# A change to a kernel

A Trainium2 kernel in Tile. Each change is traced through the code before it is run; then its result is given, and at the end why.

## The inputs

From the reference program:

~~~python
D_MODEL = 1024
BATCH = 1
SEQ = 1024
DEPTH = 1
DEC_BATCH = 8
DEC_SEQ = 4
PAST_LEN = 2048
PAGE_SIZE = 128
SSM_WIDTH = D_MODEL // 2
SSM_GROUP = 16
N_SSM_GROUPS = SSM_WIDTH // SSM_GROUP
SSM_STATE = 64
SSM_BLOCK = 128
HEAD_DIM = 64
ATTN_WIDTH = D_MODEL - SSM_WIDTH
N_HEADS = ATTN_WIDTH // HEAD_DIM
N_KV_HEADS = 2
GQA_GROUP = N_HEADS // N_KV_HEADS
Q_WIDTH = N_HEADS * HEAD_DIM
KV_WIDTH = N_KV_HEADS * HEAD_DIM
WINDOW = 128
ROPE_THETA = 500000.0
ROPE_DIM = HEAD_DIM // 4
N_MEM = 256
MEM_HEADS = 4
MEM_HEAD_DIM = D_MODEL // MEM_HEADS
D_FF = 2816
RMS_EPS = 1e-6
IN_WIDTH = SSM_WIDTH + Q_WIDTH + 2 * KV_WIDTH
NEG_INF = -1e30
kernel_name = "hymba_s5_swa_sink_macaron_memory_step"
_first_inputs = setup_inputs
_narrow_inputs = setup_inputs
~~~

The reference program's inputs, by name, type and shape:

~~~text
x_prompt: float32 [1, 1024, 1024]
x_sample: float32 [8, 4, 1024]
state_ssm_re: float32 [8, 32, 64]
state_ssm_im: float32 [8, 32, 64]
cache_swa_k: float32 [8, 128, 2, 64]
cache_swa_v: float32 [8, 128, 2, 64]
cache_mem_k: float32 [8, 256, 4, 256]
cache_mem_v: float32 [8, 256, 4, 256]
mem_prompt: float32 [1, 256, 1024]
ffn1_pre_g: float32 [1024]
ffn1_w_gate: float32 [1024, 2816]
ffn1_w_up: float32 [1024, 2816]
ffn1_w_down: float32 [2816, 1024]
ffn1_post_g: float32 [1024]
mix_pre_g: float32 [1024]
w_in: float32 [1024, 1280]
ssm_a_re: float32 [32, 64]
ssm_a_im: float32 [32, 64]
ssm_log_step: float32 [32]
ssm_b_re: float32 [32, 64, 16]
ssm_b_im: float32 [32, 64, 16]
ssm_c_re: float32 [32, 16, 64]
ssm_c_im: float32 [32, 16, 64]
ssm_d: float32 [512]
ssm_w_glu: float32 [512, 512]
ssm_b_glu: float32 [512]
attn_sinks: float32 [8]
ssm_out_g: float32 [512]
attn_out_g: float32 [512]
w_out: float32 [1024, 1024]
mix_post_g: float32 [1024]
mem_norm_g: float32 [1024]
w_mem_q: float32 [1024, 1024]
w_mem_k: float32 [1024, 1024]
w_mem_v: float32 [1024, 1024]
w_mem_o: float32 [1024, 1024]
xa_pre_g: float32 [1024]
xa_post_g: float32 [1024]
ffn2_pre_g: float32 [1024]
ffn2_w_gate: float32 [1024, 2816]
ffn2_w_up: float32 [1024, 2816]
ffn2_w_down: float32 [2816, 1024]
ffn2_post_g: float32 [1024]
~~~

## The kernel

This version passes the check below. Parts that the changes do not touch are left out, as marked.

~~~python
import math
from contextlib import contextmanager
import concourse.bass as bass
import concourse.tile as tile
from concourse import mybir
F32 = mybir.dt.float32
F32R = mybir.dt.float32r
I32 = mybir.dt.int32
AF = mybir.ActivationFunctionType
ALU = mybir.AluOpType
AX = mybir.AxisListType
PSUM = bass.MemoryType.PSUM
NT = 352
NP = 1024
NTOK = 1056
NH = 22
EPS = 1e-6
ORDER = (2, 0, 1)
P_ATT, P_U, P_SSM, P_SWA, P_MEM, P_GLU = 10000, 20000, 0, 15000, 30000, 25000
LAG = (0, 0, 0, 54, 54, 0, 50)
MAGIC = 12582912.0
PASSES = ((0, 0), (0, 1), (1, 0))
G_FFN1_PRE, G_FFN1_POST, G_MIX_PRE, G_MIX_POST, G_XA_PRE, G_XA_POST, G_FFN2_PRE, G_FFN2_POST, G_MEM, G_CAT = range(10)
SP_W, SP_WS, SP_M, SP_C, SP_CS, SP_COS, SP_SIN, SP_N = 0, 64, 192, 320, 464, 592, 720, 848
def decoder_step(tc, a, o, dbg=None, upto=99):
    nc = tc.nc
    v, sc, gp, pe, sy = nc.vector, nc.scalar, nc.gpsimd, nc.tensor, nc.sync
    dbg = dbg or {}
    def pool(name, side):
        return tc.alloc_tile_pool(name=name, bufs=1, side=side, reuse_waits="tile")
    const = pool("const", "left")
    wp = pool("wp", "left")
    sm = pool("sm", "left")
    pbase = tc.alloc_tile_pool(name="pbase", bufs=1, space=PSUM)
    ps = [tc.alloc_tile_pool(name="psum", bufs=1, space=PSUM)]
# ... lines 36 to 38 left out
    def X(t, shape=(128, 8, NT), dtype=F32R):
        return xp[0].tile(list(shape), dtype, name=f"X{t}", tag=f"X{t}", bufs=2)
    def R(tag, shape, bufs=1, dtype=F32, p=None):
        return (p or rp[0]).tile(list(shape), dtype, name=tag, tag=tag, bufs=bufs)
    def K(i):
        return kp_.tile([128, 2816], F32, name=f"K{i}", tag=f"K{i}", bufs=1)
    def K8(i):
        return K(i).rearrange("p (k n) -> p k n", n=NT)
    def Q(n=NT):
        return sm.tile([128, NT], F32, name="q", tag="q", bufs=3)[:, :n]
    def S(n=NT):
        return sm.tile([128, NT], F32, name="sq", tag="sq", bufs=2)[:, :n]
    def tiny(w=8, tag="ti", bufs=12):
        return sm.tile([128, 8], F32, name=tag, tag=tag, bufs=bufs)[:, :w]
    turn = [ps[0]] * 6
    def bank():
        turn.append(turn.pop(0))
        return turn[-1].tile([128, 512], F32, name="mm", tag="mm", bufs=turn.count(turn[-1]))
    def pbank():
        return pbase.tile([128, 512], F32, name="px", tag="px", bufs=2)
    def wbank(tag, bufs=1):
        return ps[0].tile([128, 512], F32, name=tag, tag=tag, bufs=bufs)
    def at(base):
        tc.cur_priority = base
    @contextmanager
    def later(n):
        here = tc.cur_priority
        tc.cur_priority = here + n
        yield
        tc.cur_priority = here
    def cload(p, name, shape):
        t = p.tile(shape, F32, name="c_" + name)
        sy.dma_start(t, a[name])
        return t
    def scratch(name, shape):
        return tc.dram_tile(shape, F32, name=name)
    def dump(name, t):
        if name in dbg:
            sy.dma_start(dbg[name], t)
    def loadw(src):
        raw = wp.tile([128, 1024], F32, name="raw", tag="raw", bufs=2)
        sy.dma_start(raw, src)
        w = wp.tile([128, 2, 1024], F32R, name="w", tag="w", bufs=6)
        sc.activation(w[:, 0], raw, AF.Copy)
        gp.tensor_sub(w[:, 1], raw, w[:, 0].bitcast(F32))
        return w
    def mm3(p, w, col, x, k, first, last, n=NT):
        for i, (wa, xa) in enumerate(PASSES):
            pe.matmul(p, w[:, wa, col:col + 128], x[xa][:, k, :n],
                      start=first and i == 0, stop=last and i == 2)
    def sqsum(chunks, n=NT, eng=v):
        tot = sm.tile([128, NT], F32, name="tot", tag="tot", bufs=2)[:, :n]
        for i, c in enumerate(chunks):
            if i == 0:
                sc.activation(tot, c, AF.Square)
            else:
                q = S(n)
                sc.activation(q, c, AF.Square)
                eng.tensor_add(tot, tot, q)
        return tot
    def rsqrt(ms, y, t):
        v.tensor_scalar(y.bitcast(I32), ms.bitcast(I32), -0.5, float(0x5F1FFFF9), op0=ALU.mult, op1=ALU.add)
        v.scalar_tensor_tensor(t, y, -0.703952253, y, op0=ALU.mult, op1=ALU.mult)
        v.tensor_mul(t, t, ms)
        v.scalar_tensor_tensor(y, t, 0.703952253 * 2.38924456, y, op0=ALU.add, op1=ALU.mult)
        v.tensor_mul(t, y, y)
        v.tensor_mul(t, t, ms)
        v.tensor_scalar(ms, t, 0.375, -1.25, op0=ALU.mult, op1=ALU.add)
        v.tensor_mul(t, t, ms)
        v.scalar_tensor_tensor(y, t, 1.875, y, op0=ALU.add, op1=ALU.mult)
    def rstd(tot, n=NT, factor=1.0, tag="y", bufs=2, lag=0, cols=None, p=None):
        nb = -(-n // 128)
        nb += n % nb != 0
        w = n // nb
        p = pbank() if p is None else p
        with later(lag):
            for m in range(nb):
                pe.matmul(p[:w, m:m + 1], tot[:, m * w:m * w + w], ones[:, 0:1], start=True, stop=True)
        ms, r, t = tiny(nb), tiny(nb) if cols is None else cols, tiny(nb)
        v.tensor_scalar(ms[:w], p[:w, 0:nb], factor, EPS, op0=ALU.mult, op1=ALU.add)
        rsqrt(ms[:w], r[:w], t[:w])
        with later(lag // 2):
            for m in range(nb):
                pe.matmul(p[:, 8 + m * w:8 + m * w + w], r[:w, m:m + 1].to_broadcast([w, 128]), ident[:w, :w],
                          start=True, stop=True)
        y = sm.tile([128, NT], F32, name=tag, tag=tag, bufs=bufs)[:, :n]
        sc.activation(y, p[:, 8:8 + n], AF.Copy)
        return y
    def split(x, hi, lo, lo_eng):
        sc.activation(hi, x, AF.Copy)
        lo_eng.tensor_sub(lo, x, hi.bitcast(F32))
    def gain(i, k):
        return gains[:, i * 8 + k:i * 8 + k + 1]
    def normed(x, gi, rs, hi, lo):
        t = Q()
        v.scalar_tensor_tensor(t, x, gi, rs, op0=ALU.mult, op1=ALU.mult)
        split(t, hi, lo, gp)
    def halves(t, h, gi):
        hi, lo = X(t), X(t)
        for k in range(8):
            sc.activation(hi[:, k], h[:, k], AF.Copy, scale=gain(gi, k))
            v.scalar_tensor_tensor(lo[:, k], h[:, k], gain(gi, k), hi[:, k].bitcast(F32),
                                   op0=ALU.mult, op1=ALU.subtract)
        return hi, lo
    def pre_rstd(h, lag=0, eng=v):
        return rstd(sqsum([h[:, k] for k in range(8)], eng=eng), tag="rs", bufs=3, lag=lag)
    def prenorm(t, h, gi):
        return halves(t, h, gi) + (pre_rstd(h),)
    def postnorm(y, gi, resid, alone=False):
        rs = rstd(sqsum([y[:, k] for k in range(8)]))
        for k in range(8):
            v.scalar_tensor_tensor(y[:, k], y[:, k], gain(gi, k), rs, op0=ALU.mult, op1=ALU.mult)
            (v if alone and k % 3 == 2 else gp).tensor_add(y[:, k], resid(k), y[:, k])
    def ffn(xn, wg, wu, wd, order, home, finish, filler, ready=None):
        acc = {}
        def gate_up(w, t, h, j):
            pg, pu = bank(), bank()
            for p, ww in ((pg, w[0]), (pu, w[1])):
                for k in range(8):
                    mm3(p[:, :NT], ww, k * 128, xn[t], k, k == 0, k == 7)
            s, u = R("sg", [128, NT], 2), Q()
            v.tensor_mul(s, pg[:, :NT], xn[t][2])
            sc.activation(s, s, AF.Silu)
            v.tensor_mul(u, pu[:, :NT], xn[t][2])
            v.tensor_mul(s, s, u)
            split(s, h[:, j, 0], h[:, j, 1], v)
        def down(w, t, h, first):
            if first:
                acc[t] = K8(home[t])
            for cs in (range(4), range(4, 8)):
                p = {c: bank() for c in cs}
                for j in range(2):
                    for c in cs:
                        for i, (wa, xa) in enumerate(PASSES):
                            pe.matmul(p[c][:, :NT], w[j][:, wa, c * 128:c * 128 + 128], h[:, j, xa],
                                      start=j == 0 and i == 0, stop=j == 1 and i == 2)
                for c in cs:
                    if first:
                        sc.activation(acc[t][:, c], p[c][:, :NT], AF.Copy)
                    else:
                        v.tensor_add(acc[t][:, c], acc[t][:, c], p[c][:, :NT])
        for g in range(NH // 2):
            if g == 0 and ready:
                ws, ds = ready
            else:
                ws = [(loadw(wg[2 * g + j]), loadw(wu[2 * g + j])) for j in range(2)]
                ds = [loadw(wd[2 * g + j]) for j in range(2)]
            hid = {}
            def gu(t):
                hid[t] = R("hid", [128, 2, 2, NT], 3, F32R)
                for j in range(2):
                    gate_up(ws[j], t, hid[t], j)
                    filler()
            last = g == NH // 2 - 1
            for n in (0, 1, 3, 4, 2, 5) if last else (0, 1, 3, 2, 4, 5):
                what, t = "down" if n > 2 else "gu", order[n % 3]
                if what == "gu":
                    gu(t)
                else:
                    down(ds, t, hid[t], g == 0)
                    if last:
                        finish(t, acc[t])
                    else:
                        filler()
    ident = cload(const, "ident", [128, 128])
    gains = cload(const, "gains", [128, 88])
    ones = const.tile([128, 128], F32, name="ones")
    v.memset(ones, 1.0 / 1024)
    unit = const.tile([128, 128], F32, name="unit")
    v.memset(unit, 1.0)
    rho = const.tile([128, 32], F32, name="rho")
    for gi in (G_FFN1_POST, G_FFN2_POST):
        v.tensor_scalar(gains[:, gi * 8:gi * 8 + 8], gains[:, gi * 8:gi * 8 + 8], 0.5, None, op0=ALU.mult)
    spp = [scratch(f"sp{g}", [128, 2, SP_N]) for g in range(16)]
    spd = [spp[g // 2][:, g % 2] for g in range(32)]
    rd = scratch("rd", [128, 256])
    hd = [[scratch(f"h{i}_{t}", [128, 8, NT]) for t in range(3)] for i in range(3)]
    def memory_kv():
        def half():
            return wp.tile([128, 2, 1024], F32R, name="w", tag="w", bufs=6).rearrange(
                "p a (b n) -> p (a b) n", n=256)
        hi, lo = half(), half()
        tot = sm.tile([128, NT], F32, name="tot", tag="tot", bufs=2)[:, :256]
        for f in range(2):
            raw = wp.tile([128, 1024], F32, name="raw", tag="raw", bufs=2).rearrange("p (k n) -> p k n", n=256)
            sy.dma_start(raw, a["memT"][:, 4 * f:4 * f + 4])
            for i in range(4):
                k = 4 * f + i
                sc.activation(hi[:, k], raw[:, i], AF.Copy, scale=gain(G_MEM, k))
                v.scalar_tensor_tensor(lo[:, k], raw[:, i], gain(G_MEM, k), hi[:, k].bitcast(F32),
                                       op0=ALU.mult, op1=ALU.subtract)
                q = tot if k == 0 else S(256)
                sc.activation(q, raw[:, i], AF.Square)
                if k:
                    v.tensor_add(tot, tot, q)
        x = (hi, lo)
        rc = const.tile([128, 2], F32, name="rc")
        rs = rstd(tot, 256, cols=rc)
        for c in range(8):
            w = loadw(a["w_mem_k"][c])
            p = pbank()
            for k in range(8):
                mm3(p[:, :256], w, k * 128, x, k, k == 0, k == 7, 256)
            q = Q(256)
            v.tensor_mul(q, p[:, :256], rs)
            sc.dma_start(o["pmk"][:, c], q)
        for f in range(4):
            p = [pbank(), pbank()]
            for h in range(2):
                w = loadw(a["w_mem_v"][f, h])
                for i in range(4):
                    k = 4 * h + i
                    for m in range(2):
                        for n, (wa, xa) in enumerate(PASSES):
                            pe.matmul(p[m][:, :256], x[xa][:, k, m * 128:m * 128 + 128],
                                      w[:, wa, i * 256:i * 256 + 256], start=k == 0 and n == 0, stop=k == 7 and n == 2)
            for m in range(2):
                q = Q(256)
                v.tensor_scalar(q, p[m][:, :256], rc[:, m:m + 1], None, op0=ALU.mult)
                sc.dma_start(o["pmv"][:, m, f * 256:f * 256 + 256], q)
    def ssm_prep():
        B = K(3)
        pos = [0]
        def take(n):
            r = B[:, pos[0]:pos[0] + n]
            pos[0] += n
            assert pos[0] <= 2816
            return r
        def tt(out, x, y, op=ALU.mult):
            v.tensor_tensor(out, x, y, op)
        def stt(out, x, s, y, op0, op1):
            v.scalar_tensor_tensor(out, x, s, y, op0=op0, op1=op1)
        def ts(out, x, s1, s2=None, op0=ALU.mult, op1=None):
            if s2 is None:
                v.tensor_scalar(out, x, s1, None, op0=op0)
            else:
                v.tensor_scalar(out, x, s1, s2, op0=op0, op1=op1)
# ... lines 276 to 278 left out
        LR = lre.rearrange("p (g j) -> p g j", j=9)
        LI = lim.rearrange("p (g j) -> p g j", j=9)
        tbc, tbs = take(224), take(224)
        TBC = tbc.rearrange("p (k g) -> p k g", g=32)
        TBS = tbs.rearrange("p (k g) -> p k g", g=32)
        cre, cim = take(32), take(32)
        base = pos[0]
        def exp_(x, w):
            k, r, p, xc = w
            ts(xc, x, -87.0, 88.0, ALU.max, ALU.min)
            ts(k, xc, 1.4426950408889634, MAGIC, ALU.mult, ALU.add)
            ts(k, k, -MAGIC, None, ALU.add)
# ... lines 291 to 299 left out
        def phase1():
            sy.dma_start(par, a["ssm_par"])
            w = [take(32) for _ in range(12)]
            dt = exp_(ls, w[0:4])
# ... lines 304 to 319 left out
            S_ = [(-1) ** i / math.factorial(2 * i + 1) for i in range(8)][::-1]
            C_ = [(-1) ** i / math.factorial(2 * i) for i in range(9)][::-1]
# ... lines 322 to 354 left out
            while m < 8:
                br = LR[:, :, m:m + 1].to_broadcast([128, 32, m])
                bi = LI[:, :, m:m + 1].to_broadcast([128, 32, m])
                xr, xi = LR[:, :, 1:m + 1], LI[:, :, 1:m + 1]
                tt(u[:, :, :m], xr, br)
# ... lines 360 to 382 left out
            s0 = take(512)
            sy.dma_start(s0, a["s0"])
            R = s0[:, :256].rearrange("p (g b) -> p g b", b=8)
            Q = s0[:, 256:].rearrange("p (g b) -> p g b", b=8)
            ts(w[0], LI[:, :, 4], s1)
            tt(R, R, LR[:, :, 4:5].to_broadcast([128, 32, 8]))
            tt(Q, Q, w[0][:, :, None].to_broadcast([128, 32, 8]))
            tt(R, R, Q, ALU.subtract)
            sc.dma_start(rd, s0[:, :256])
        def tables(q):
            pos[0] = base
            C = take(512).rearrange("p (g c) -> p g c", c=128)
            Z = take(512).rearrange("p (g c) -> p g c", c=128)
# ... lines 396 to 399 left out
            for k in range(7):
                m = 1 << k
                bc = TBC[:, k, 4 * q:4 * q + 4][:, :, None].to_broadcast([128, 4, m])
                bs = TBS[:, k, 4 * q:4 * q + 4][:, :, None].to_broadcast([128, 4, m])
                tt(u[:, :, :m], C[:, :, :m], bc)
                tt(w[:, :, :m], Z[:, :, :m], bs)
# ... lines 406 to 412 left out
        def groups(q):
            pos[0] = base
            bc = take(256)
            sy.dma_start(bc, a["ssm_bc"][q])
            B1, B2, C1, C2 = (bc[:, 64 * i:64 * i + 64].rearrange("p (g h) -> p g h", h=16) for i in range(4))
            bb, bb2, t64 = (take(64).rearrange("p (g h) -> p g h", h=16) for _ in range(3))
            gs = slice(4 * q, 4 * q + 4)
            cr = cre[:, gs][:, :, None].to_broadcast([128, 4, 16])
            ci = cim[:, gs][:, :, None].to_broadcast([128, 4, 16])
            ts(B2, B2, s1)
            ts(C1, C1, s1)
# ... lines 424 to 434 left out
            def j3(x, n=9):
                return x.rearrange("p (j h) -> p j h", h=16)[:, :n]
            for i in range(4):
                g = 4 * q + i
                def hb(x, n):
                    return x[:, i][:, None, :].to_broadcast([128, n, 16])
                def jb(x, j0, n):
                    return x[:, g, j0:j0 + n][:, :, None].to_broadcast([128, n, 16])
                tt(j3(t1), hb(C1, 9), jb(LR, 0, 9))
                tt(j3(t2), hb(C2, 9), jb(LI, 0, 9))
# ... lines 445 to 450 left out
                tt(wt, t1[:, :128], t2[:, :128], ALU.subtract)
                yield
                p = pbank()
                pe.transpose(p[:, 0:128], wt, ident)
                sc.activation(w8[:, 0:128], p[:, 0:128], AF.Copy)
                sc.activation(w8[:, 128:192], p[:, 0:64], AF.Copy, scale=-1.0)
                kp = sm.tile([128, 256], F32, name="kp", tag="tot", bufs=2)
                gp.memset(kp[:16, 0:128], 0.0)
                p = pbank()
                pe.matmul(p[:16, 0:128], bb[:, i], clx[:, 0:128], start=True, stop=True)
                sc.activation(kp[:16, 128:256], p[:16, 0:128], AF.Copy)
                kd = scratch(f"kp{g}", [16, 256])
                sc.dma_start(kd, kp[:16])
                src = bass.AP(tensor=kd.tensor, offset=kd.offset + 16, ap=[[16, 8], [256, 16], [1, 128]])
                sc.dma_start(spd[g][:, SP_M:SP_M + 128], src)
                sc.dma_start(spd[g][:, SP_W:SP_W + 192], w8[:, 0:192])
                sc.dma_start(spd[g][:, SP_C:SP_C + 272], cx)
                yield
        for _ in range(11):
            yield
        phase1()
        yield
        for q in range(8):
            tables(q)
            yield
            yield
            yield from groups(q)
    mid, marks = {}, {}
    def load_x(i, src):
        x = K8(i)
        for k in range(0, 8, 2):
            sy.dma_start(x[:, k:k + 2], src[:, k:k + 2])
        return x
    def finish1(t, y):
        marks[t] = tc.cur_priority
        x = load_x(3, a["xT"][t])
        postnorm(y, G_FFN1_POST, lambda k: x[:, k])
        sc.dma_start(hd[0][t], y)
        mid[t] = prenorm(t, y, G_MIX_PRE)
    xn, xr, ws, ds = {}, {}, [], []
    def load_pair(j):
        ws.append((loadw(a["wg1"][j]), loadw(a["wu1"][j])))
# ... lines 493 to 514 left out
    def end():
        for p in (rp[0], kp_, xp[0], ps[0], pmm, pbase, sm, wp, const):
            p.release()
# ... lines 518 to 521 left out
    vT = mp.tile([128, NTOK + 128], F32, name="vT")
    mask = cload(mp, "mask", [128, 256])
    sinks = cload(mp, "sinks", [128, 9])
    qT = mp.tile([128, 4, NTOK], F32, name="qT")
    k2, k0 = K(2), K(0)
# ... lines 527 to 530 left out
    def proj(w, t, p=None):
        p = bank() if p is None else p
        for k in range(8):
            mm3(p[:, :NT], w, k * 128, mid[t], k, k == 0, k == 7)
        return p[:, :NT]
    after = tc.cur_priority
# ... lines 537 to 541 left out
    def rope(x, s, rt):
        v.stream_shuffle(s, x, swap)
        gp.tensor_mul(s, s, rt[:, 1])
        v.tensor_mul(x, x, rt[:, 0])
# ... lines 546 to 576 left out
    ps[0] = tc.alloc_tile_pool(name="psw", bufs=1, space=PSUM)
    base = tc.cur_priority
    at(base + P_ATT)
    def softmax_tail(sct, nh, mx, sk, width):
        nm, den, es = (tiny(8, "ta", 16) for _ in range(3))
        v.tensor_scalar(nm[:, :nh], mx[:, :nh], -1.0, None, op0=ALU.mult)
        for h in range(nh):
            sc.activation(sct[:, h], sct[:, h], AF.Exp, bias=nm[:, h:h + 1], scale=1.0, accum_out=den[:, h:h + 1])
        v.tensor_add(es[:, :nh], sk, nm[:, :nh])
        sc.activation(es[:, :nh], es[:, :nh], AF.Exp)
        v.tensor_add(den[:, :nh], den[:, :nh], es[:, :nh])
        v.reciprocal(den[:, :nh], den[:, :nh])
        for h in range(nh):
            v.tensor_scalar(sct[:, h], sct[:, h], den[:, h:h + 1], None, op0=ALU.mult)
# ... lines 591 to 596 left out
    def scores(b, half):
        k0, w = (b - 1) * 128, 256
# ... lines 599 to 603 left out
        qs = slice(b * 128, b * 128 + 128)
# ... lines 605 to 615 left out
        return b, half, st, k0, w, qs
    def combine(b, half, st, k0, w, qs):
        po = wbank("po")
        nb = w // 128
# ... lines 620 to 633 left out
    def attend(blocks):
        held = None
        for b in blocks:
            for half in range(2):
                now = scores(b, half)
                if held:
                    combine(*held)
                held = now
        combine(*held)
# ... lines 643 to 653 left out
    def L(tag, shape, bufs=1):
        return sp_.tile(list(shape), F32, name=tag, tag=tag, bufs=bufs)
# ... lines 656 to 658 left out
    def ssm():
# ... lines 660 to 663 left out
        U, YT, YS = {}, {}, {}
# ... lines 665 to 690 left out
        def advance(j, pr):
# ... lines 692 to 695 left out
            A = p[:, 0:256].rearrange("p (i c) -> p i c", c=128)
# ... lines 697 to 706 left out
            for i in range(2):
                v.tensor_tensor_scan(z[:, i], rho[:, g0 + i:g0 + i + 1].to_broadcast([128, 128]), x[:, i],
                                     0.0, op0=ALU.mult, op1=ALU.add)
            for q, f in zip(zz, (SP_COS, SP_SIN)):
# ... lines 711 to 713 left out
        def emit(j, pr, sp, zz):
            ug, g0 = U[j], 8 * j + 2 * pr
            if pr == 0:
                YT[j] = L("yt", [128, 8, 8, 16])
                YS[j] = L("ys", [8, 4, 8, 16])
            py = wbank("sy")
            for i in range(2):
                g = g0 + i
                ub = ug[:, 2 * pr + i, 128:136]
                pe.matmul(py[:, 384 + 8 * i:392 + 8 * i], sp[:, i, SP_W:SP_W + 128], ub, start=True, stop=True)
                ys = py[:8, 256 + 64 * i:320 + 64 * i]
                pe.matmul(ys, ub, sp[:, i, SP_M + 64:SP_M + 128], start=True, stop=False)
                pe.matmul(ys, s0[:, g * 8:g * 8 + 8], sp[:, i, SP_C + 16:SP_C + 80], start=False, stop=True)
                Y = py[:, i * 128:i * 128 + 128]
                pe.matmul(Y, ug[:, 2 * pr + i, 0:128], sp[:, i, SP_M:SP_M + 128], start=True, stop=False)
                pe.matmul(Y, zz[0][:, i, 0:128], sp[:, i, SP_C + 16:SP_C + 144], start=False, stop=False)
                pe.matmul(Y, zz[1][:, i, 0:128], sp[:, i, SP_CS:SP_CS + 128], start=False, stop=True)
            gs = slice(2 * pr, 2 * pr + 2)
            sc.activation(YT[j][:, :, gs, :].rearrange("p t g h -> p g t h"),
                          py[:, :256].rearrange("p (g t h) -> p g t h", g=2, h=16), AF.Copy)
            sc.activation(YS[j][:, :, gs, :].rearrange("p t g h -> p g t h"),
                          py[:8, 256:384].rearrange("p (g t h) -> p g t h", g=2, h=16), AF.Copy)
            v.tensor_add(s4g[:, g0:g0 + 2], s4g[:, g0:g0 + 2], py[:, 384:400].rearrange("p (g b) -> p g b", b=8))
            for q in range(2):
                v.tensor_copy(fin[:, q, g0:g0 + 2], zz[q][:, :, 128])
        def spread(j):
            u = uT[j // 2][:, j % 2]
            d = gains[:, 80 + j:81 + j]
            for q in range(2):
                p = wbank("su")
                for i in range(4):
                    pe.transpose(p[:, i * 128:i * 128 + 128],
                                 YT[j][:, 4 * q + i].rearrange("p g h -> p (g h)"), ident)
                uu = u[:, 0:NP].rearrange("p (c t) -> p t c", t=8)[:, 4 * q:4 * q + 4]
                v.scalar_tensor_tensor(uu, uu, d, p.rearrange("p (t c) -> p t c", t=4), op0=ALU.mult, op1=ALU.add)
            p = wbank("su")
            for t in range(4):
                pe.transpose(p[:, t * 8:t * 8 + 8], YS[j][:, t].rearrange("p k h -> p (k h)"), ident[:8, :8])
            uu = u[:, NP:NTOK].rearrange("p (b t) -> p t b", t=4)
            v.scalar_tensor_tensor(uu, uu, d, p[:, :32].rearrange("p (t b) -> p t b", t=4), op0=ALU.mult, op1=ALU.add)
        pairs = [(j, pr) for j in range(4) for pr in range(4)]
        gather(0)
        held = advance(0, 0)
        for n, (j, pr) in enumerate(pairs):
            if pr == 2 and j < 3:
                gather(j + 1)
            now = advance(*pairs[n + 1]) if n < 15 else None
            emit(*held)
            held = now
            if pr == 3:
                spread(j)
                if j == 1:
                    sc.activation(uT[0], uT[0], AF.Gelu_apprx_tanh)
        p = wbank("su")
        pe.matmul(p[:, :32], ident, fin[:, 0], start=True, stop=False)
        pe.matmul(p[:, :32], perm, fin[:, 1], start=False, stop=True)
        fo = L("z", [128, 32])
        v.tensor_copy(fo, p[:, :32])
# ... lines 772 to 779 left out
    kc, vc, smask = L("kc", [128, 8, 128]), L("vc", [128, 8, 128]), L("smask", [128, 2, 160])
    sy.dma_start(kc, a["swa_kT"])
    sy.dma_start(vc, a["swa_v"])
    sy.dma_start(smask, a["smask"])
    def swa_sample():
        qb = L("qb", [128, 8, 32])
        gp.memset(qb, 0.0)
        kn = L("kn", [128, 32])
        for g in range(2):
            r = slice(64 * g, 64 * g + 64)
            gp.tensor_copy(qb[r, :, 16 * g:16 * g + 16].rearrange("p b (c t) -> p b c t", c=4),
                           qT[r, :, NP:NTOK].rearrange("p c (b t) -> p b c t", t=4))
            gp.tensor_copy(kn[r], kz[r, g, NP:NTOK])
        p = wbank("ac", 2)
        ps_ = p[:, :320].rearrange("p (f s) -> p f s", f=2)
        for b in range(8):
            r = slice(32 * (b % 4), 32 * (b % 4) + 32)
            pe.matmul(ps_[r, b // 4, 0:128], qb[:, b], kc[:, b], start=True, stop=True,
                      tile_position=(0, 32 * (b % 4)))
        for b in range(8):
            r = slice(32 * (b % 4), 32 * (b % 4) + 32)
            pe.matmul(ps_[r, b // 4, 128:160], qb[:, b], kn, start=True, stop=True,
                      tile_position=(0, 32 * (b % 4)))
        st, mx = L("sst", [128, 2, 160]), tiny(8, "ta", 16)
        for f in range(2):
            v.tensor_tensor_reduce(out=st[:, f], in0=ps_[:, f], in1=smask[:, f], scale=0.125,
                                   scalar=sinks[:, 8:9], op0=ALU.add, op1=ALU.max, accum_out=mx[:, f:f + 1])
        softmax_tail(st, 2, mx, sinks[:, 8:9].to_broadcast([128, 2]), 160)
        p1, p2 = wbank("ac", 2), wbank("po")
        for f in range(2):
            pe.transpose(p1[:, f * 128:f * 128 + 128], st[:, f, 0:128], ident)
            pe.transpose(p2[:32, f * 128:f * 128 + 128], st[:, f, 128:160], ident)
        t1, t2 = L("t1", [128, 256]), L("t2", [128, 256])
        v.tensor_copy(t1, p1[:, :256])
        v.tensor_copy(t2[:32], p2[:32, :256])
        p = wbank("ac", 2)
        for b in range(8):
            f, r4 = b // 4, 32 * (b % 4)
            r = slice(r4, r4 + 32)
            pe.matmul(p[r, f * 128:f * 128 + 128], t1[:, f * 128 + r4:f * 128 + r4 + 32], vc[:, b],
                      start=True, stop=False, tile_position=(0, r4))
            pe.matmul(p[r, f * 128:f * 128 + 128], t2[:32, f * 128 + r4:f * 128 + r4 + 32], vT[:32, NTOK:NTOK + 128],
                      start=False, stop=True, tile_position=(0, r4))
        ot = L("t1", [128, 256])
        v.tensor_copy(ot, p[:, :256])
        p = wbank("ac", 2)
        for f in range(2):
            pe.transpose(p[:, f * 128:f * 128 + 128], ot[:, f * 128:f * 128 + 128], ident)
        for f in range(2):
            for g in range(2):
# ... lines 830 to 834 left out
    def arm(t):
        arms[t] = rstd(sqsum([qT[:, c, t * NT:(t + 1) * NT] for c in range(4)]), factor=2.0, tag="rs", bufs=3,
                       p=wbank("ac", 2))
    swa_sample()
    arm(2)
# ... lines 840 to 849 left out
    ps[0] = tc.alloc_tile_pool(name="psum2", bufs=1, space=PSUM)
    pmm = ps[0]
    ps[0] = tc.alloc_tile_pool(name="psg", bufs=1, space=PSUM)
# ... lines 853 to 856 left out
    def cat(t, f):
        cols = slice(t * NT, (t + 1) * NT)
        return [qT[:, c, cols] for c in range(4)] if f else [uT[j // 2][:, j % 2, cols] for j in range(4)]
    def cat_norm(t, f, rs):
        for n, x in enumerate(cat(t, f)):
            k = 4 * f + n
            q = Q()
            v.scalar_tensor_tensor(q, x, gain(G_CAT, k), rs, op0=ALU.mult, op1=ALU.mult)
            split(q, mixed[t][0][:, k], mixed[t][1][:, k], v if n % 2 else gp)
    for t in ORDER:
        gl[t] = X(t)
        for i in range(2):
            g = uT[i][:, :, t * NT:(t + 1) * NT]
            if i:
                sc.activation(g, g, AF.Gelu_apprx_tanh)
            split(g, gl[t][:, 2 * i:2 * i + 2], gl[t][:, 4 + 2 * i:6 + 2 * i], gp if i else v)
    def glu(t):
        ch = cat(t, 0)
        for c in range(4):
            p = pbank()
            for k in range(4):
                for i, (wa, xa) in enumerate(PASSES):
                    o0 = ((c % 2) * 4 + k) * 128
                    pe.matmul(p[:, :NT], wgl[c // 2][:, wa, o0:o0 + 128], gl[t][:, 4 * xa + k],
                              start=k == 0 and i == 0, stop=k == 3 and i == 2)
            q = S()
            sc.activation(q, p[:, :NT], AF.Sigmoid, bias=gains[:, 84 + c:85 + c])
            (gp if c % 2 else v).tensor_mul(ch[c], ch[c], q)
        dump(f"ysm{t}", uT[0][:, :, t * NT:(t + 1) * NT])
        mixed[t] = (X(t), X(t))
# ... lines 887 to 897 left out
    ys = [2, 3]
    def project(src, xs, order, done, before=lambda t: None, filler=lambda: None, ks=range(8)):
        res = [loadw(src[c]) for c in range(4)]
        for t in order:
            before(t)
            ys.append(ys.pop(0))
            y = K8(ys[-1])
            for c in range(8):
                w = res[c] if c < 4 else loadw(src[c])
                p = bank()
                for k in ks:
# ... lines 909 to 911 left out
                else:
                    sc.activation(y[:, c], p[:, :NT], AF.Copy)
                filler()
            done(t, y)
    def resid(src):
        def get(k):
            hcs.append(hcs.pop(0))
            x = hcs[-1]
            sy.dma_start(x, src[:, k])
            return x
        return get
    xa, cx, xn = {}, {}, {}
    def after_out(t, y):
        postnorm(y, G_MIX_POST, resid(hd[0][t]))
        sc.dma_start(hd[1][t], y)
        xa[t] = prenorm(t, y, G_XA_PRE)
    k0, k1 = K(0), K(1)
    mk = k0[:, :2048].rearrange("p (k m) -> p k m", k=8)
    pts = [k0[:, 2048:2560].rearrange("p (m i q) -> p m i q", m=2, i=2),
           R("PT", [128, 2, 2, 128])]
    mv = k1[:, :2048].rearrange("p (m n) -> p m n", m=2)
# ... lines 933 to 935 left out
    ps[0] = tc.alloc_tile_pool(name="psx", bufs=1, space=PSUM)
    turn[:] = [pmm] * 2
    sy.dma_start(mk, o["pmk"])
    sy.dma_start(mv, o["pmv"])
    def mem_prompt(t, qx):
        hi, lo = cx[t]
        n = NT if t < 2 else NP - 2 * NT
        for hp in range(2):
            for c0 in range(0, n, 128):
                bs = min(128, n - c0)
                p = wbank("cs", 2)
                for i in range(2):
                    for d in range(2):
                        k = 2 * (2 * hp + i) + d
                        pe.matmul(p[:bs, i * 256:i * 256 + 256], qx[:, k, c0:c0 + bs], mk[:, k],
                                  start=d == 0, stop=d == 1)
                nm, den = tiny(2, "ta", 16), tiny(2, "ta", 16)
                v.tensor_reduce(nm[:bs], p[:bs].rearrange("p (i m) -> p i m", i=2), AX.X, ALU.max, negate=True)
                v.tensor_scalar(nm[:bs], nm[:bs], 1.0 / 16, None, op0=ALU.mult)
                e = R("P", [128, 2, 256], 2)
                for i in range(2):
                    sc.activation(e[:bs, i], p[:bs, i * 256:i * 256 + 256], AF.Exp, bias=nm[:bs, i:i + 1],
                                  scale=1.0 / 16, accum_out=den[:bs, i:i + 1])
                v.reciprocal(den[:bs], den[:bs])
                for i in range(2):
                    v.tensor_scalar(e[:bs, i], e[:bs, i], den[:bs, i:i + 1], None, op0=ALU.mult)
                p = wbank("cs", 2)
                p4 = p.rearrange("p (m i q) -> p m i q", m=2, i=2)
                for m in range(2):
                    for i in range(2):
                        pe.transpose(p4[:, m, i, :bs], e[:bs, i, m * 128:m * 128 + 128], ident[:bs, :bs])
                pts.append(pts.pop(0))
                pt = pts[-1]
                v.tensor_copy(pt[:, :, :, :bs], p4[:, :, :, :bs])
                p = wbank("cv").rearrange("p (k q) -> p k q", k=4)
                for i in range(2):
                    for d in range(2):
                        k = 2 * (2 * hp + i) + d
                        for m in range(2):
                            pe.matmul(p[:, 2 * i + d, :bs], mv[:, m, k * 128:k * 128 + 128], pt[:, m, i, :bs],
                                      start=m == 0, stop=m == 1)
                ks, cs = slice(4 * hp, 4 * hp + 4), slice(c0, c0 + bs)
                sc.activation(hi[:, ks, cs], p[:, :, :bs], AF.Copy)
                v.tensor_sub(lo[:, ks, cs], p[:, :, :bs], hi[:, ks, cs].bitcast(F32))
    def mem_sample(qx):
        hi, lo = cx[2]
        c0 = NP - 2 * NT
        qs = k0[:, 2560:2816].rearrange("p (k n) -> p k n", k=8)
        v.tensor_copy(qs, qx[:, :, c0:NT])
        yield
        def sweep(src, dst, x):
            for b in range(8):
                m = R("kv", [128, 2, 4, 256], 2)
                for i in range(2):
                    sy.dma_start(m[:, i], src[b, i])
                for h in range(4):
                    for n in range(2):
                        for i in range(2):
                            pe.matmul(dst(n, h, b), m[:, i, h, n * 128:n * 128 + 128], x(i, h, b),
                                      start=i == 0, stop=i == 1)
                    if h % 2:
                        yield
        p = wbank("sw")
        pv = p[:, 0:256].rearrange("p (n b h t) -> p n h b t", n=2, h=4, t=4)
        yield from sweep(a["mem_kT"], lambda n, h, b: pv[:, n, h, b], lambda i, h, b: qs[:, 2 * h + i, 4 * b:4 * b + 4])
        e = Q(256).rearrange("p (m k) -> p m k", m=2)
        v.tensor_copy(e.rearrange("p m k -> p (m k)"), p[:, 0:256])
        p = wbank("sw")
        for m in range(2):
            pe.transpose(p[:, m * 128:m * 128 + 128], e[:, m], ident)
        p = p[:, 0:256]
        nm, den = tiny(1, "tq", 2), tiny(1, "tq", 2)
        v.tensor_reduce(nm, p, AX.X, ALU.max, negate=True)
        v.tensor_scalar(nm, nm, 1.0 / 16, None, op0=ALU.mult)
        e = Q(256).rearrange("p (m k) -> p m k", m=2)
        sc.activation(e.rearrange("p m k -> p (m k)"), p, AF.Exp, bias=nm, scale=1.0 / 16, accum_out=den)
        v.reciprocal(den, den)
        v.tensor_scalar(e, e, den, None, op0=ALU.mult)
        p = wbank("sw")
        for m in range(2):
            pe.transpose(p[:, m * 128:m * 128 + 128], e[:, m], ident)
        ev = qs.rearrange("p k n -> p (k n)").rearrange("p (m b h t) -> p m h b t", m=2, h=4, t=4)
        v.tensor_copy(qs.rearrange("p k n -> p (k n)"), p[:, 0:256])
        p = wbank("sw")[:, 0:256].rearrange("p (k n) -> p k n", k=8)
        yield from sweep(a["mem_v"], lambda n, h, b: p[:, 2 * h + n, 4 * b:4 * b + 4], lambda i, h, b: ev[:, i, h, b])
        sc.activation(hi[:, :, c0:NT], p, AF.Copy)
        v.tensor_sub(lo[:, :, c0:NT], p, hi[:, :, c0:NT].bitcast(F32))
    sample = []
    def step():
        for g in sample:
            next(g, None)
    def after_q(t, y):
        cx[t] = (X(t), X(t))
        if t == 2:
            sample.append(mem_sample(y))
            step()
        mem_prompt(t, y)
    project(a["w_mem_q"], xa, ORDER, after_q, filler=step)
    def drain(t):
        while t == 2 and next(sample[0], 0) is None:
            pass
    def after_o(t, y):
        postnorm(y, G_XA_POST, resid(hd[1][t]))
        sc.dma_start(hd[2][t], y)
        xn[t] = prenorm(t, y, G_FFN2_PRE)
    project(a["w_mem_o"], cx, (0, 1, 2), after_o, drain, step)
    ps[0].release()
    ps[0] = tc.alloc_tile_pool(name="psf", bufs=1, space=PSUM)
    turn[:] = [pmm] * 2 + [ps[0]] * 4
    rp[0].release()
    rp[0] = pool("f2", "right")
    def finish2(t, y):
        x = load_x(2, hd[2][t])
        postnorm(y, G_FFN2_POST, lambda k: x[:, k], t == 2)
        for k in range(0, 8, 2):
            sc.dma_start(o["yT"][t, :, k:k + 2], y[:, k:k + 2])
    ffn(xn, a["wg2"], a["wu2"], a["wd2"], (0, 1, 2), (0, 1, 3), finish2, lambda: None)
    return end()
def _layout(i):
    import numpy as np
    c = np.ascontiguousarray
    f = np.float32
    def wl(w, m=128):
        k, n = w.shape
        return c(w.reshape(k // 128, 128, n // m, m).transpose(2, 1, 0, 3).reshape(n // m, 128, k // 128 * m))
    def vec(x):
        return x.reshape(-1, 128).T
    heads = [4 * g + cc for cc in range(4) for g in range(2)]
    hcols = np.concatenate([np.arange(h * 64, h * 64 + 64) for h in heads])
    x = np.concatenate([i["x_prompt"].reshape(1024, 1024), i["x_sample"].reshape(32, 1024)], 0)
    d = {"xT": c(x.reshape(3, NT, 8, 128).transpose(0, 3, 2, 1))}
    d["ident"] = np.eye(128, dtype=f)
    d["gains"] = c(np.concatenate(
        [vec(i[n]) for n in ("ffn1_pre_g", "ffn1_post_g", "mix_pre_g", "mix_post_g", "xa_pre_g", "xa_post_g",
# ... lines 1070 to 1082 left out
    def rows2(re, im):
        return np.concatenate([re, im], 0)
    ar, ai = i["ssm_a_re"].T, i["ssm_a_im"].T
    ls = np.broadcast_to(i["ssm_log_step"][None, :], (128, 32))
    sign = np.concatenate([np.ones((64, 1), f), -np.ones((64, 1), f)], 0)
    d["ssm_par"] = c(np.concatenate([rows2(ar, ar), rows2(ai, ai), ls, sign], 1))
    br, bi = (i[n].transpose(1, 0, 2) for n in ("ssm_b_re", "ssm_b_im"))
# ... lines 1090 to 1099 left out
    pos = np.concatenate([np.arange(1024), np.tile(2048 + np.arange(4), 8)]).astype(f)
# ... lines 1101 to 1126 left out
    d["swa_kn"], d["swa_vn"] = c(ck[:, 4:]), c(cv[:, 4:])
    d["mem_kT"] = c(i["cache_mem_k"].reshape(8, 256, 4, 2, 128).transpose(0, 3, 4, 2, 1))
    d["mem_v"] = i["cache_mem_v"].reshape(8, 2, 128, 4, 256)
    return d
_OUTS = {"yT": (3, 128, 8, NT), "p_state": (128, 32), "s_state": (128, 256), "pk": (128, 160), "pv": (128, 160),
         "pmk": (128, 8, 256), "pmv": (128, 2, 1024), "skc": (8, 124, 128), "svc": (8, 124, 128)}
def _unlay(r):
# ... lines 1134 to 1138 left out
    def new(n):
        return r[n][:, 128:].T.reshape(8, 4, 2, 64)
    return (c(y[:1024].reshape(1, 1024, 1024)), c(y[1024:].reshape(8, 4, 1024)),
            c(ps[0][None]), c(ps[1][None]),
            c(r["pk"][:, :128].T.reshape(1, 128, 2, 64)), c(r["pv"][:, :128].T.reshape(1, 128, 2, 64)),
            c(r["pmk"].transpose(2, 1, 0).reshape(1, 256, 4, 256)),
            c(r["pmv"].transpose(1, 0, 2).reshape(1, 256, 4, 256)),
            c(ss[0]), c(ss[1]),
            np.concatenate([r["skc"].reshape(8, 124, 2, 64), new("pk")], 1),
            np.concatenate([r["svc"].reshape(8, 124, 2, 64), new("pv")], 1))
def kernel(**inputs):
    import numpy as np
    import concourse.bacc as bacc
    from concourse.bass_utils import run_bass_kernel_spmd
    arrays = _layout({n: np.asarray(x) for n, x in inputs.items()})
    nc = bacc.Bacc("TRN2", target_bir_lowering=False, num_devices=1)
    a = {n: nc.dram_tensor(n, x.shape, F32, kind="ExternalInput").ap() for n, x in arrays.items()}
    o = {n: nc.dram_tensor("o_" + n, s, F32, kind="ExternalOutput").ap() for n, s in _OUTS.items()}
    with tile.TileContext(nc, schedule_with_timeline_sim=True) as tc:
        decoder_step(tc, a, o)
    r = run_bass_kernel_spmd(nc, [{n: x for n, x in arrays.items()}], core_ids=[0]).results[0]
    return _unlay({n: r["o_" + n] for n in _OUTS})
~~~

## The check

Each version is built for the chip and then run in the instruction-level simulator with its race detector on. The run must end, and the outputs must be finite and agree with the reference within bounds. A version can fail by a data race, a semaphore race, a deadlock, NaN or inf, wrong values, a read of memory that it has not written, or a refusal by the build. The simulator fills memory that was never written with NaN and refuses most reads of bytes that still belong to an earlier tile. Tile gives a tile its slot at its first write; tiles of one tag take their slots in the order in which the code first writes them, while other ready work may be reordered; a deadlock over slots is found when the kernel is built. The race detector takes semaphore waits and drains, with what follows from them, as order. Queue order serves between TensorE's matmuls and transposes, except in the row-tile case below; on another engine it does not order a compute instruction's write after an earlier compute instruction's read, whatever the distance. It also counts as data races, when nothing orders them, two engines on one PSUM bank and 32-partition quadrant, reads included; two matmuls from different row tiles of one tiling mode into one bank and quadrant; and two Pool instructions in which different Q7 cores both read or both write the same 16 partitions, the cores being counted from each operand's start partition. A wait on an engine's compute instruction covers its earlier compute instructions. Most reads of SBUF or PSUM bytes last written under another tensor's name are refused, padding included.

## Change 1, to the kernel above

~~~diff
--- before.py
+++ after.py
@@ -108,18 +108,18 @@
         v.scalar_tensor_tensor(y, t, 1.875, y, op0=ALU.add, op1=ALU.mult)
     def rstd(tot, n=NT, factor=1.0, tag="y", bufs=2, lag=0, cols=None, p=None):
         nb = -(-n // 128)
-        nb += n % nb != 0
-        w = n // nb
+        w = -(-n // nb)
+        starts = [min(m * w, n - w) for m in range(nb)]
         p = pbank() if p is None else p
         with later(lag):
-            for m in range(nb):
-                pe.matmul(p[:w, m:m + 1], tot[:, m * w:m * w + w], ones[:, 0:1], start=True, stop=True)
+            for m, j in enumerate(starts):
+                pe.matmul(p[:w, m:m + 1], tot[:, j:j + w], ones, start=True, stop=True)
         ms, r, t = tiny(nb), tiny(nb) if cols is None else cols, tiny(nb)
         v.tensor_scalar(ms[:w], p[:w, 0:nb], factor, EPS, op0=ALU.mult, op1=ALU.add)
         rsqrt(ms[:w], r[:w], t[:w])
         with later(lag // 2):
-            for m in range(nb):
-                pe.matmul(p[:, 8 + m * w:8 + m * w + w], r[:w, m:m + 1].to_broadcast([w, 128]), ident[:w, :w],
+            for m, j in enumerate(starts):
+                pe.matmul(p[:, 8 + j:8 + j + w], r[:w, m:m + 1].to_broadcast([w, 128]), ident[:w, :w],
                           start=True, stop=True)
         y = sm.tile([128, NT], F32, name=tag, tag=tag, bufs=bufs)[:, :n]
         sc.activation(y, p[:, 8:8 + n], AF.Copy)
@@ -202,10 +202,8 @@
                         filler()
     ident = cload(const, "ident", [128, 128])
     gains = cload(const, "gains", [128, 88])
-    ones = const.tile([128, 128], F32, name="ones")
+    ones = const.tile([128, 1], F32, name="ones")
     v.memset(ones, 1.0 / 1024)
-    unit = const.tile([128, 128], F32, name="unit")
-    v.memset(unit, 1.0)
     rho = const.tile([128, 32], F32, name="rho")
     for gi in (G_FFN1_POST, G_FFN2_POST):
         v.tensor_scalar(gains[:, gi * 8:gi * 8 + 8], gains[:, gi * 8:gi * 8 + 8], 0.5, None, op0=ALU.mult)
@@ -980,29 +978,26 @@
     def mem_sample(qx):
         hi, lo = cx[2]
         c0 = NP - 2 * NT
-        qs = k0[:, 2560:2816].rearrange("p (k n) -> p k n", k=8)
-        v.tensor_copy(qs, qx[:, :, c0:NT])
+        def spread(src):
+            z = R("qz", [128, 1056], 2)
+            gp.memset(z, 0.0)
+            for h in range(4):
+                v.tensor_copy(z[:, h * 256:h * 256 + 288].rearrange("p (b x) -> p b x", x=36)[:, :, 0:4],
+                              src[:, h].rearrange("p (b t) -> p b t", t=4))
+            return z[:, 0:1024].rearrange("p (h b c) -> p h b c", h=4, c=32)
+        def sweep(p, src, z):
+            for d in range(2):
+                for b in range(8):
+                    m = R("kv", [128, 4, 256], 2)
+                    sy.dma_start(m, src[b, d])
+                    for h in range(4):
+                        pe.matmul(p[32 * h:32 * h + 32, 0:256], z[d][:, h, b], m[:, h],
+                                  start=d == 0 and b == 0, stop=d == 1 and b == 7, tile_position=(0, 32 * h))
+                    yield
+        z = [spread(qx[:, d::2, c0:NT]) for d in range(2)]
         yield
-        def sweep(src, dst, x):
-            for b in range(8):
-                m = R("kv", [128, 2, 4, 256], 2)
-                for i in range(2):
-                    sy.dma_start(m[:, i], src[b, i])
-                for h in range(4):
-                    for n in range(2):
-                        for i in range(2):
-                            pe.matmul(dst(n, h, b), m[:, i, h, n * 128:n * 128 + 128], x(i, h, b),
-                                      start=i == 0, stop=i == 1)
-                    if h % 2:
-                        yield
         p = wbank("sw")
-        pv = p[:, 0:256].rearrange("p (n b h t) -> p n h b t", n=2, h=4, t=4)
-        yield from sweep(a["mem_kT"], lambda n, h, b: pv[:, n, h, b], lambda i, h, b: qs[:, 2 * h + i, 4 * b:4 * b + 4])
-        e = Q(256).rearrange("p (m k) -> p m k", m=2)
-        v.tensor_copy(e.rearrange("p m k -> p (m k)"), p[:, 0:256])
-        p = wbank("sw")
-        for m in range(2):
-            pe.transpose(p[:, m * 128:m * 128 + 128], e[:, m], ident)
+        yield from sweep(p, a["mem_kT"], z)
         p = p[:, 0:256]
         nm, den = tiny(1, "tq", 2), tiny(1, "tq", 2)
         v.tensor_reduce(nm, p, AX.X, ALU.max, negate=True)
@@ -1014,12 +1009,18 @@
         p = wbank("sw")
         for m in range(2):
             pe.transpose(p[:, m * 128:m * 128 + 128], e[:, m], ident)
-        ev = qs.rearrange("p k n -> p (k n)").rearrange("p (m b h t) -> p m h b t", m=2, h=4, t=4)
-        v.tensor_copy(qs.rearrange("p k n -> p (k n)"), p[:, 0:256])
-        p = wbank("sw")[:, 0:256].rearrange("p (k n) -> p k n", k=8)
-        yield from sweep(a["mem_v"], lambda n, h, b: p[:, 2 * h + n, 4 * b:4 * b + 4], lambda i, h, b: ev[:, i, h, b])
-        sc.activation(hi[:, :, c0:NT], p, AF.Copy)
-        v.tensor_sub(lo[:, :, c0:NT], p, hi[:, :, c0:NT].bitcast(F32))
+        z = [spread(p[:, m * 128:m * 128 + 128].rearrange("p (h c) -> p h c", h=4)) for m in range(2)]
+        p = wbank("sw")
+        yield from sweep(p, a["mem_v"], z)
+        e = Q(256).rearrange("p (m k) -> p m k", m=2)
+        v.tensor_copy(e.rearrange("p m k -> p (m k)"), p[:, 0:256])
+        p = wbank("sw")
+        for d in range(2):
+            pe.transpose(p[:, d * 128:d * 128 + 128], e[:, d], ident)
+        for d in range(2):
+            s = p[:, d * 128:d * 128 + 128].rearrange("p (h c) -> p h c", h=4)
+            sc.activation(hi[:, d::2, c0:NT], s, AF.Copy)
+            v.tensor_sub(lo[:, d::2, c0:NT], s, hi[:, d::2, c0:NT].bitcast(F32))
     sample = []
     def step():
         for g in sample:
~~~

### Trace

1. Hunks in order.
- `rstd` top: the block split changes from `nb` equal blocks to overlapping `starts`; touches `p`, `tot`, `ones`, the widths of `tiny(nb)`.
- `rstd` second loop: writes `p[:, 8 + j:8 + j + w]`.
- `ones` shrinks to [128, 1]; `unit` and its memset go.
- `mem_sample` head: `qs` in `k0` goes; new tag `qz` ([128, 1056], 2 slots); `kv` shrinks to [128, 4, 256]; column-tiled matmuls into `wbank("sw")`.
- `mem_sample` tail: second `spread` and `sweep`, one `Q(256)`, two transposes, strided writes to `hi`, `lo`.

2. `rstd` split. For n = 352: nb = 3, w = ceil(352/3) = 118, starts = [0, 118, min(236, 234) = 234]; the last block ends at 352. For n = 256: nb = 2, w = 128, starts [0, 128], as before, so `rc` [128, 2] keeps its meaning. `tot[:, 234:352]` lies inside the tile. The first matmuls write `p[:118, 0:3]`, and `tensor_scalar` reads exactly `p[:w, 0:nb]`. `ones` now has the shape that `ones[:, 0:1]` had.

3. Does the overlap add twice? Block 1 writes columns 126..243, block 2 writes 242..359, sharing 242 and 243 (tokens 234, 235). Each matmul has `start=True, stop=True`. The Trainium skill, PSUM — Partial Sum Buffer, states that such a matmul clears the written-bits and overwrites its output, leaving other bytes intact. Both blocks hold the same value for those tokens, and both use row tile 0 (K = 118), so TensorE queue order serves. `p[:, 8:360]` is fully written before the Copy, and 360 ≤ 512.

4. Removed `unit` and narrowed `ones`. No printed line reads `unit`, and `rstd` is the only printed reader of `ones`. Uses in the left-out parts cannot be checked. The memset carried no wait for any printed reader.

5. `spread` indices. `src` is [128, 4, 32]: `qx[:, d::2, 320:352]` takes k = d, d+2, d+4, d+6, that is k = 2h + d, matching the old `qs[:, 2 * h + i]`. The destination for head h is `z[:, h*256 : h*256+288]`, 8 groups of 36, first 4 of each: offset h·256 + 36b + t. The largest slice ends at 768 + 288 = 1056, the tile width. The view `(h b c)` with c = 32 reads offset h·256 + 32b + c, so the data sit at c = 4b + t: b = 0 gives c 0..3, b = 3 gives 108 − 96 = 12..15, b = 7 gives 252 − 224 = 28..31. The last written offset is h·256 + 255, so nothing spills into the next head. All else is zero from `gp.memset(z, 0.0)`, a whole-tile SBUF write that Tile orders before the copies.

6. First `sweep`, values. lhsT `z[d][:, h, b]` is [128, 32], rhs `m[:, h]` is [128, 256], output `p[32h:32h+32, 0:256]`, 1 KiB of one bank. `mem_kT` is reshaped (b, mem, h, d, p) and transposed to (b, d, p, h, mem), so `src[b, d]` is [128, 4, 256], the shape of `m`. Row 4b + t of quadrant h receives q·k from trip (0, b) and trip (1, b); the other 14 trips add zero columns times finite keys. The rows are (h, b, t), where the old code had (b, h, t); the softmax is per row and indifferent.

7. Four groups open in one bank: does one `start` clear another? At d = 0, b = 0 each h issues `start=True` with M = 32 at partition 32h. The zero region is the bank times the quadrants written, so h = 1 clears quadrant 1 only. Groups in different quadrants are independent. All four are column tiles of row tile 0, with `tile_position=(0, 32 * h)` equal to the output's first partition. Interleaved work in `mem_prompt` and `project` uses `cs`, `cv`, `mm`, `px`, other banks, so no foreign `start` lands in `sw` during the 16 trips.

8. Second `spread` reads PSUM. `pe.transpose` of `e[:, m]` gives [mem chunk m, (h, b, t)], read as (h, c). `v.tensor_copy` from PSUM to SBUF in fp32 is legal; GpSimd touches only `z`. Only VectorE reads that bank. `mem_v[b, d]` is [128 mem rows, 4, 256], so d is the memory chunk on both operands. The output is [(h, b, t), 256 head dims]; transposing half d gives [dim, (h, c)], written to k = 2h + d, columns 320..351, the old `2 * h + n`. `hi` by ScalarE and `lo` by VectorE read one bank, but `lo` reads `hi`, and Tile serializes engines on a bank; for d = 1 the Copy follows the d = 0 `tensor_sub` under the same bank tracking.

9. Slots. `qz`, 2 slots: tiles 1 and 2 are last read by sweep 1; tiles 3 and 4 need those slots, and their memsets wait on matmuls that depend only on `kv` loads and `sw`. `sw`, 1 slot: scores, released after Exp; transposes, released after the copies into `qz` 3 and 4; second sweep, released after the copy to `e`; last transposes. No tile needs its successor. `kv`, 2 slots, rotates one load per trip. Each `Q(256)` is taken and consumed between two yields.

10. Yield count. Yields: 1 + 16 + 16 = 33, the same as before (1 + 8·2 + 8·2). `ORDER` starts at t = 2: `step()` in `after_q` takes yield 1, the 16 fillers of t = 0 and 1 take yields 2..17, the fillers of t = 0, 1 in the `w_mem_o` projection take 18..33, and `drain(2)` runs the tail before `cx[2]` is read. `qx` is read wholly in the first step, before its `K` slot is rewritten at t = 1. A memset waiting on GpSimd at step 18 waits only for matmuls written earlier in program order.

11. Space. Old `kv`: 2·4·256·4 = 8192 B × 2 = 16384 B. New: `kv` 4096 × 2 = 8192 B plus `qz` 4224 × 2 = 8448 B, 16640 B, so +256 B on the right side. Left side: `unit` frees 512 B and `ones` falls from 512 B to a padded few bytes. The net is a fall; PSUM tags are unchanged.

12. Weighing. No certain fault was found. The riskiest new access is the accumulation of four interleaved groups in the `sw` bank, closed by `p[32 * h:32 * h + 32, 0:256]` with `start=d == 0 and b == 0`, one quadrant per group. The remaining exposure is an unseen use of `unit` or `ones`. The forecast is a pass.

Verdict before the run: it passes the check (chance of passing: 82 in 100).

### Result

The version passed the check.

## Why change 1 passed

A near version read memory that it had not written, or went out of bounds:

~~~text
RuntimeError: Attempt to read data for psum tensor px_189 (id: 1) accessed memory that's partially uninitialized
~~~

From that version to this one:

~~~diff
--- before.py
+++ after.py
@@ -110,15 +110,15 @@
         nb = -(-n // 128)
         w = -(-n // nb)
-        ws = [min(w, n - m * w) for m in range(nb)]
+        starts = [min(m * w, n - w) for m in range(nb)]
         p = pbank() if p is None else p
         with later(lag):
-            for m, b in enumerate(ws):
-                pe.matmul(p[:b, m:m + 1], tot[:, m * w:m * w + b], ones[:, 0:1], start=True, stop=True)
+            for m, j in enumerate(starts):
+                pe.matmul(p[:w, m:m + 1], tot[:, j:j + w], ones, start=True, stop=True)
         ms, r, t = tiny(nb), tiny(nb) if cols is None else cols, tiny(nb)
         v.tensor_scalar(ms[:w], p[:w, 0:nb], factor, EPS, op0=ALU.mult, op1=ALU.add)
         rsqrt(ms[:w], r[:w], t[:w])
         with later(lag // 2):
-            for m, b in enumerate(ws):
-                pe.matmul(p[:, 8 + m * w:8 + m * w + b], r[:b, m:m + 1].to_broadcast([b, 128]), ident[:b, :b],
+            for m, j in enumerate(starts):
+                pe.matmul(p[:, 8 + j:8 + j + w], r[:w, m:m + 1].to_broadcast([w, 128]), ident[:w, :w],
                           start=True, stop=True)
         y = sm.tile([128, NT], F32, name=tag, tag=tag, bufs=bufs)[:, :n]
@@ -203,8 +203,6 @@
     ident = cload(const, "ident", [128, 128])
     gains = cload(const, "gains", [128, 88])
-    ones = const.tile([128, 128], F32, name="ones")
+    ones = const.tile([128, 1], F32, name="ones")
     v.memset(ones, 1.0 / 1024)
-    unit = const.tile([128, 128], F32, name="unit")
-    v.memset(unit, 1.0)
     rho = const.tile([128, 32], F32, name="rho")
     for gi in (G_FFN1_POST, G_FFN2_POST):
~~~

The weakest place was `rstd` at n = 352, where nb = 3 and w = 118, and 3 · 118 = 354 overshoots by two. `v.tensor_scalar(ms[:w], p[:w, 0:nb], ...)` reads 118 partitions of all three columns, so every column must be written on 118 partitions. The line that ensures this is `starts = [min(m * w, n - w) for m in range(nb)]`: starts 0, 118, 234, each block a full w wide, written as `p[:w, m:m + 1]`.

The near version used `ws = [min(w, n - m * w) ...]`, which gives 118, 118, 116. Its last matmul wrote `p[:b, m:m + 1]` on partitions 0..115 only, leaving partitions 116 and 117 of column 2 unwritten under the same read. The message names `px_189`, a tile of `pbank()`, as partially uninitialized; it does not name the reader. The other PSUM read in `rstd`, `p[:, 8:8 + n]`, was fully written in the near version too (columns 8..125, 126..243, 244..359), and the diff changes no other PSUM write, which leaves that `tensor_scalar`. The rule, that a read like this `tensor_scalar`'s must cover only written bytes, comes from the check and the message. The kernel before the change was protected by `nb += n % nb != 0`: four blocks of 88.

The overlap at columns 242 and 243 is overwritten, not summed, because each matmul has `start=True`, as the Trainium skill, PSUM — Partial Sum Buffer, states. A chip run: not run.

The trace in hindsight. The forecast was right. Step 2 decided it: starts 0, 118, 234, writes to `p[:118, 0:3]`, matched against the read `p[:w, 0:nb]`; step 3 closed the overlap. Step 12 ranked the four `sw` groups as riskiest, whereas the near version broke at the `rstd` read. Step 4 rested on left-out lines; the pass settles that no unseen line needs `unit` or a wider `ones`. Step 10's filler counts and step 11's net space also leaned partly on left-out lines of `project` and the pools, and the build and the simulator run show only that the tiles fit and the order is sound, not the counts themselves.

To carry over. When a length is split into blocks that do not divide it evenly, compare the partitions each block's matmul writes with the rectangle the next instruction reads from PSUM; where that read takes the full width of every block, full-width overlapping blocks cover it, a short last block does not.
